# Band attention: probability transposes split into two 64-row halves, with a re-laid `prob_t` and new evacuation copies

A Trainium2 kernel in raw Bass, reviewed for correctness before it was run.

## The reference

~~~python
import math
import jax
import jax.numpy as jnp
from jax import lax
import numpy as np
D_MODEL = 1024
BATCH = 1
SEQ = 2048
DEPTH = 2
CHUNK = 64
HEAD_DIM = 64
RMS_EPS = 1e-6
ATTN_SCALE = HEAD_DIM ** -0.5
A_HEADS = 4
A_V_DIM = 2 * HEAD_DIM
A_QK = A_HEADS * 2 * HEAD_DIM
A_WIDTH = A_HEADS * A_V_DIM
A_Q_BLOCK = 128
B_HEADS = 8
B_KV_HEADS = 2
B_GROUP = B_HEADS // B_KV_HEADS
B_WIDTH = B_HEADS * HEAD_DIM
B_KV = B_KV_HEADS * HEAD_DIM
WINDOW = 128
WINDOW_CHUNKS = WINDOW // CHUNK
T5_BUCKETS = 32
T5_MAX_DIST = 128
C_HEADS = 16
C_WIDTH = C_HEADS * HEAD_DIM
C_LEFT_CHUNKS = 8
C_BAND = (C_LEFT_CHUNKS + 1) * CHUNK
C_REL_CLIP = 128
EVEN_SIZES = (A_QK, A_QK, A_WIDTH, A_WIDTH, B_WIDTH, B_KV, B_KV, B_WIDTH)
EVEN_IN = 2 * A_QK + 2 * A_WIDTH + 2 * B_WIDTH + 2 * B_KV
EVEN_OUT = A_WIDTH + B_WIDTH
ODD_IN = 4 * C_WIDTH
N_EVEN = (DEPTH + 1) // 2
N_ODD = DEPTH // 2
kernel_name = 'chunk_causal_hybrid_diffattn_swa_chunkattn'
def rms_norm(x, g):
    xf = x.astype(jnp.float32)
    y = xf * lax.rsqrt(jnp.mean(xf * xf, axis=-1, keepdims=True) + RMS_EPS)
    return (y * g.astype(jnp.float32)).astype(x.dtype)
def t5_bucket(rel):
    nb = T5_BUCKETS // 2
    max_exact = nb // 2
    ret = jnp.where(rel > 0, nb, 0)
    n = jnp.abs(rel)
    nf = jnp.maximum(n, 1).astype(jnp.float32)
    large = max_exact + (jnp.log(nf / max_exact) / math.log(T5_MAX_DIST / max_exact)
                         * (nb - max_exact)).astype(jnp.int32)
    large = jnp.minimum(large, nb - 1)
    return ret + jnp.where(n < max_exact, n, large)
def diff_attention(q, k, v, bias_table, lam_p, subln_g, lam_init):
    bsz, seq = q.shape[0], q.shape[1]
    nblk = seq // A_Q_BLOCK
    q = q.transpose(0, 2, 3, 1, 4)
    k = k.transpose(0, 2, 3, 1, 4)
    v = v.transpose(0, 2, 1, 3)
    lp = lam_p.astype(jnp.float32)
    lam = jnp.exp(jnp.sum(lp[0] * lp[1])) - jnp.exp(jnp.sum(lp[2] * lp[3])) + lam_init
    qb = q.reshape(bsz, A_HEADS, 2, nblk, A_Q_BLOCK, HEAD_DIM).transpose(3, 0, 1, 2, 4, 5)
    kpos = jnp.arange(seq)
    def block(args):
        qi, i = args
        qpos = i * A_Q_BLOCK + jnp.arange(A_Q_BLOCK)
        rel = kpos[None, :] - qpos[:, None]
        bias = bias_table[t5_bucket(rel)].astype(jnp.float32).transpose(2, 0, 1)[:, None]
        allowed = (kpos[None, :] // CHUNK) <= (qpos[:, None] // CHUNK)
        s = jnp.einsum('bhmqd,bhmkd->bhmqk', qi, k,
                       preferred_element_type=jnp.float32) * ATTN_SCALE + bias
        p = jax.nn.softmax(jnp.where(allowed, s, -jnp.inf), axis=-1)
        attn = p[:, :, 0] - lam * p[:, :, 1]
        return jnp.einsum('bhqk,bhkd->bhqd', attn.astype(v.dtype), v)
    o = lax.map(block, (qb, jnp.arange(nblk)))
    o = o.transpose(1, 0, 3, 2, 4).reshape(bsz, seq, A_HEADS, A_V_DIM)
    o = rms_norm(o, subln_g) * (1.0 - lam_init)
    return o.reshape(bsz, seq, A_WIDTH)
def swa_sink_attention(q, k, v, bias_table, sinks):
    bsz, seq = q.shape[0], q.shape[1]
    nc = seq // CHUNK
    pad = (WINDOW_CHUNKS - 1) * CHUNK
    qc = q.reshape(bsz, nc, CHUNK, B_KV_HEADS, B_GROUP, HEAD_DIM)
    def band(t):
        tp = jnp.pad(t, ((0, 0), (pad, 0), (0, 0), (0, 0))).reshape(
            bsz, nc + WINDOW_CHUNKS - 1, CHUNK, B_KV_HEADS, HEAD_DIM)
        return jnp.concatenate([tp[:, j:j + nc] for j in range(WINDOW_CHUNKS)], axis=2)
    kb, vb = band(k), band(v)
    koff = jnp.arange(WINDOW) - pad
    rel = koff[None, :] - jnp.arange(CHUNK)[:, None]
    bias = bias_table[t5_bucket(rel)].astype(jnp.float32).transpose(2, 0, 1).reshape(
        B_KV_HEADS, B_GROUP, 1, CHUNK, WINDOW)
    valid = (jnp.arange(nc)[:, None] * CHUNK + koff[None, :]) >= 0
    s = jnp.einsum('bcqhgd,bckhd->bhgcqk', qc, kb,
                   preferred_element_type=jnp.float32) * ATTN_SCALE + bias
    s = jnp.where(valid[:, None, :], s, -jnp.inf)
    sink = jnp.broadcast_to(sinks.astype(jnp.float32).reshape(1, B_KV_HEADS, B_GROUP, 1, 1, 1),
                            s.shape[:-1] + (1,))
    p = jax.nn.softmax(jnp.concatenate([s, sink], axis=-1), axis=-1)[..., :WINDOW]
    o = jnp.einsum('bhgcqk,bckhd->bcqhgd', p.astype(v.dtype), vb)
    return o.reshape(bsz, seq, B_WIDTH)
def chunk_attention(q, k, v, rel_table):
    bsz, seq = q.shape[0], q.shape[1]
    nc = seq // CHUNK
    pad = C_LEFT_CHUNKS * CHUNK
    qc = q.reshape(bsz, nc, CHUNK, C_HEADS, HEAD_DIM).transpose(1, 0, 3, 2, 4)
    kp = jnp.pad(k, ((0, 0), (pad, 0), (0, 0), (0, 0))).transpose(0, 2, 1, 3)
    vp = jnp.pad(v, ((0, 0), (pad, 0), (0, 0), (0, 0))).transpose(0, 2, 1, 3)
    koff = jnp.arange(C_BAND) - pad
    rel = jnp.clip(koff[None, :] - jnp.arange(CHUNK)[:, None], -C_REL_CLIP, C_REL_CLIP) + C_REL_CLIP
    bias = rel_table[:, rel].astype(jnp.float32)
    def one_chunk(args):
        qi, c = args
        start = c * CHUNK
        kb = lax.dynamic_slice_in_dim(kp, start, C_BAND, axis=2)
        vb = lax.dynamic_slice_in_dim(vp, start, C_BAND, axis=2)
        s = jnp.einsum('bhqd,bhkd->bhqk', qi, kb,
                       preferred_element_type=jnp.float32) * ATTN_SCALE + bias
        s = jnp.where((start + koff) >= 0, s, -jnp.inf)
        p = jax.nn.softmax(s, axis=-1)
        return jnp.einsum('bhqk,bhkd->bhqd', p.astype(vb.dtype), vb)
    o = lax.map(one_chunk, (qc, jnp.arange(nc)))
    return o.transpose(1, 0, 3, 2, 4).reshape(bsz, seq, C_WIDTH)
def setup_inputs(seed: int = 0) -> dict:
    key = jax.random.key(seed)
    ks = jax.random.split(key, 12)
    def nrm(k, shape, scale):
        return jax.random.normal(k, shape, jnp.float32) * scale
    return {
        'x': nrm(ks[0], (BATCH, SEQ, D_MODEL), 1.0),
        'norm_g': 1.0 + nrm(ks[1], (DEPTH, D_MODEL), 0.02),
        'final_g': 1.0 + nrm(ks[2], (D_MODEL,), 0.02),
        't5_table': nrm(ks[3], (T5_BUCKETS, A_HEADS + B_HEADS), 0.2),
        'w_in_even': nrm(ks[4], (N_EVEN, D_MODEL, EVEN_IN), D_MODEL ** -0.5),
        'w_out_even': nrm(ks[5], (N_EVEN, EVEN_OUT, D_MODEL), EVEN_OUT ** -0.5),
        'lam_params': nrm(ks[6], (N_EVEN, 4, HEAD_DIM), 0.1),
        'subln_g': 1.0 + nrm(ks[7], (N_EVEN, A_V_DIM), 0.02),
        'sinks': nrm(ks[8], (N_EVEN, B_HEADS), 0.5),
        'w_in_odd': nrm(ks[9], (N_ODD, D_MODEL, ODD_IN), D_MODEL ** -0.5),
        'w_out_odd': nrm(ks[10], (N_ODD, C_WIDTH, D_MODEL), C_WIDTH ** -0.5),
        'c_rel_bias': nrm(ks[11], (N_ODD, C_HEADS, 2 * C_REL_CLIP + 1), 0.2),
    }
def reference(x, norm_g, final_g, t5_table, w_in_even, w_out_even, lam_params,
              subln_g, sinks, w_in_odd, w_out_odd, c_rel_bias):
    bsz, seq = x.shape[0], x.shape[1]
    even_splits = np.cumsum(EVEN_SIZES)[:-1].tolist()
    for layer in range(DEPTH):
        i = layer // 2
        h = rms_norm(x, norm_g[layer])
        if layer % 2 == 0:
            u = h @ w_in_even[i]
            aq, ak, av, ag, bq, bk, bv, bg = jnp.split(u, even_splits, axis=-1)
            lam_init = 0.8 - 0.6 * math.exp(-0.3 * layer)
            a_out = diff_attention(
                aq.reshape(bsz, seq, A_HEADS, 2, HEAD_DIM),
                ak.reshape(bsz, seq, A_HEADS, 2, HEAD_DIM),
                av.reshape(bsz, seq, A_HEADS, A_V_DIM),
                t5_table[:, :A_HEADS], lam_params[i], subln_g[i], lam_init)
            b_out = swa_sink_attention(
                bq.reshape(bsz, seq, B_HEADS, HEAD_DIM),
                bk.reshape(bsz, seq, B_KV_HEADS, HEAD_DIM),
                bv.reshape(bsz, seq, B_KV_HEADS, HEAD_DIM),
                t5_table[:, A_HEADS:], sinks[i])
            mixed = jnp.concatenate([a_out * jax.nn.silu(ag), b_out * jax.nn.silu(bg)], axis=-1)
            y = mixed @ w_out_even[i]
        else:
            u = h @ w_in_odd[i]
            cq, ck, cv, cg = jnp.split(u, 4, axis=-1)
            c_out = chunk_attention(
                cq.reshape(bsz, seq, C_HEADS, HEAD_DIM),
                ck.reshape(bsz, seq, C_HEADS, HEAD_DIM),
                cv.reshape(bsz, seq, C_HEADS, HEAD_DIM),
                c_rel_bias[i])
            y = (c_out * jax.nn.silu(cg)) @ w_out_odd[i]
        x = x + y
    return rms_norm(x, final_g)
_drawn_inputs = setup_inputs
def setup_inputs(seed=0):
    import zlib
    import numpy as np
    out = dict(_drawn_inputs(seed))
    spreads = {}
    factors = {'norm_g': 4.019, 'final_g': 7.758, 'subln_g': 8.0, 'sinks': 64.0, 'c_rel_bias': 7.612}
    for name, (base, spread) in spreads.items():
        noise = np.random.default_rng([zlib.crc32(name.encode()), seed]).standard_normal(out[name].shape)
        drawn = base * np.exp(spread * noise) if base else spread * noise
        out[name] = jnp.asarray(drawn.astype(out[name].dtype))
    for name, factor in factors.items():
        out[name] = (out[name] * factor).astype(out[name].dtype)
    return out
~~~

## The kernel before

This version passed the check below.

Parts that the change does not touch are left out, as marked.

~~~python
from contextlib import ExitStack
import concourse.bass as bass
from concourse import mybir
F32 = mybir.dt.float32
F32R = mybir.dt.float32r
ALU = mybir.AluOpType
ACT = mybir.ActivationFunctionType
AX = mybir.AxisListType
P = 128
SEQ, D = 2048, 1024
KC = D // P
TILES = SEQ // P
BLK = 512
NBLK = SEQ // BLK
TPB = BLK // P
HD = 64
EPS = 1e-6
SCALE = HD ** -0.5
A_HEADS, B_HEADS, B_GROUP, C_HEADS = 4, 8, 4, 16
BUCKETS, MAX_DIST = 32, 128
CLIP = 128
LAM_INIT = 0.2
MASKED = 1.0e30
HIGHEST = 3.0e38
NEAR = 2 * P
REL = 383
ROW = 384
SLAB = 256
# ... lines 29 to 51 left out
class Stage:
# ... lines 53 to 58 left out
    def sb(self, name, shape, dt=F32):
        return self.ctx.enter_context(self.nc.sbuf_tensor(f"{self.name}_{name}", shape, dt))
    def ps(self, name, shape):
        return self.ctx.enter_context(self.nc.psum_tensor(f"{self.name}_{name}", shape, F32))
    def sem(self, name):
        self.semaphores.append(self.ctx.enter_context(self.nc.semaphore(f"{self.name}_{name}")))
# ... lines 65 to 67 left out
def project(nc, before, name, keep, x_dram, g_dram, w_dram, w_loaded, blocks, slabs, scr, src=None, ready=None):
    with ExitStack() as ctx:
        st = Stage(nc, ctx, name, before)
        norm = g_dram is not None
        HK, HT = KC // 2, BLK
        PASSES = SEQ // (2 * HT)
# ... lines 74 to 87 left out
        XS = 4
# ... lines 89 to 121 left out
        N = len(slabs)
        G = PASSES * N
        PAIRS = TPB
        PREP = TILES // PASSES if norm else 0
        QUADS = ((0, 0), (1, 1), (1, 0), (0, 1))
# ... lines 127 to 151 left out
        V = len(vs) // PASSES
        TAKEN = (2, 4, 5, 6)
        MADE = (1, 4, 5, 6, 8, 10, 11)
# ... lines 155 to 164 left out
        def _(pool):
# ... lines 166 to 209 left out
            if norm:
                nc.gpsimd.memset(keep["ident"][:, :], 0.0).then_inc(ident_set, 1)
                pool.wait_ge(ident_set, 1)
                nc.gpsimd.affine_select(out=keep["ident"][:, :], in_=keep["ident"][:, :], compare_op=ALU.not_equal,
# ... lines 214 to 236 left out
        def _(sp):
# ... lines 238 to 270 left out
            def spread_row(r):
# ... lines 272 to 274 left out
                rows = bass.AP(tensor=one.tensor, offset=one.offset, ap=[[REL, heads], [0, P], [1, REL]])
                sp.dma_start(scr[("skew_a", "skew_b", "skew_c")[r]][:, :, 0:REL], rows).then_inc(rows_spread, 16)
            def store(n):
                (kind, factor, dest, at), first = block_of(n)
# ... lines 279 to 289 left out
                else:
                    sp.wait_ge(act_done, n + 1)
                    values = hi_out[:, buf, :].bitcast(F32).rearrange("p (t c) -> p t c", c=P)
                    for part, sem in enumerate(halves):
# ... lines 294 to 297 left out
                        else:
                            sp.dma_start(scr[dest][at // HD + part][:, first // P:first // P + TPB, :],
                                         values[:, :, part * HD:(part + 1) * HD]).then_inc(sem, 16)
            for b in range(2 * PAIRS):
                if ready is None or b >= 2:
# ... lines 303 to 331 left out
        def _(act):
# ... lines 333 to 385 left out
            def leave(n):
# ... lines 387 to 391 left out
                if kind == "v":
                    act.wait_ge(v_turned, v_index[n] + 1)
                    nc.scalar.activation(hi_out[:, buf, :].bitcast(F32), turned[v_index[n] % 2][:, :, :].rearrange("p t c -> p (t c)"), ACT.Copy).then_inc(act_done, 1)
                    return
                act.wait_ge(taken, taken_at(n))
# ... lines 397 to 466 left out
        def _(dve):
# ... lines 468 to 528 left out
            def fill_last():
                nc.vector.tensor_copy(row_c[:, 0:CLIP - 1], tab_c[:, 0:1].to_broadcast([C_HEADS, CLIP - 1]))
                chained(nc.vector.tensor_copy(row_c[:, CLIP - 1:REL], tab_c[:, 0:REL - CLIP + 1]))
                far = BUCKETS // 2 - 1
                nc.vector.tensor_scalar(row_a, row_a, tab_a[:, far:far + 1], -1.0, ALU.subtract, ALU.mult).then_inc(rows_set, 1)
                nc.vector.tensor_scalar(row_b, row_b, -1.0, None, ALU.mult).then_inc(rows_set, 1)
                nc.vector.tensor_scalar(row_c, row_c, tab_c[:, 0:1], -1.0, ALU.subtract, ALU.mult).then_inc(rows_set, 1)
# ... lines 536 to 623 left out
        def _(pe):
            def turn(q):
# ... lines 626 to 633 left out
                for side in range(2):
# ... lines 635 to 642 left out
                    for half in range(2):
                        bank = bank_of(q, 2 * side + half)
                        for c in range(HK):
                            at = (half * HK + c) * P
                            last = nc.tensor.transpose(bank[:, c, :], x_buf[u % XS][:, at:at + P], keep["ident"][:, :])
                        last.then_inc(x_turned, 1)
            def turn_values(n):
                i = v_index[n]
# ... lines 651 to 655 left out
                for t in range(TPB):
                    last = nc.tensor.transpose(turned[i % 2][:, t, :], full_out[:, n % 2, t * P:(t + 1) * P], keep["ident"][:, :])
                last.then_inc(v_turned, 1)
            def operand_ready(p, o):
                q = (p + 1) * PAIRS - 1
# ... lines 661 to 664 left out
            def product(e, k):
# ... lines 666 to 688 left out
                for c in range(HK):
                    for wt, at in ((w_hi, a_hi), (w_hi, a_lo), (w_lo, a_hi)):
                        last = nc.tensor.matmul(bank[:, :], wt[:, k, c, :], at[:, k, c, :], start=starts and step == 0, stop=step == 3 * HK - 1, skip_group_check=True)
                        step += 1
                last.then_inc(mm_done, 1)
            if norm:
                pe.wait_ge(ident_set, 2)
# ... lines 696 to 718 left out
        return st
def skewed(rows, first, heads):
    one = rows[first:first + 1, 0:1, P - 1:P]
    return bass.AP(tensor=one.tensor, offset=one.offset, ap=[[ROW - 1, P], [P * ROW, heads], [1, NEAR]])
def diff_attn(nc, before, keep, scr, ssq, share, after):
    with ExitStack() as ctx:
# ... lines 725 to 731 left out
        PART = 2 * BLK
# ... lines 733 to 737 left out
        SLOTS = 2 * TPB
# ... lines 739 to 746 left out
        RING = 3
# ... lines 748 to 756 left out
        LOADS = 13
        steps = [(h, i) for h in range(A_HEADS) for i in range(TILES)]
        G = len(steps)
# ... lines 760 to 780 left out
        def load_map(eng, h, m, n):
# ... lines 782 to 785 left out
            for part_, at, other in ((scr["qh"], 0, HD), (scr["ql"], HD, 0)):
                eng.dma_start(k_sb[b][m][at:at + HD, cols].bitcast(F32), part_[k_at:k_at + HD, cols]).then_inc(loaded, 16)
                eng.dma_start(q_sb[b][m][0][at:at + HD, cols].bitcast(F32), part_[q_at:q_at + HD, cols]).then_inc(loaded, 16)
                eng.dma_start(q_sb[b][m][1][other:other + HD, cols].bitcast(F32), part_[q_at:q_at + HD, cols]).then_inc(loaded, 16)
        @block.sync
        def _(sp):
# ... lines 792 to 816 left out
        def _(pool):
# ... lines 818 to 821 left out
            pool.wait_ge(bias_loaded, 16)
            nc.gpsimd.memset(bias[0:HD, :, PART - HD:PART], MASKED).then_inc(mask_set, 1)
            pool.wait_ge(mask_set, 3)
            pool.wait_ge(pv_done, TILES)
            after.fill_bias(pool)
        @block.tensor
        def _(pe):
            def qk(g, m):
# ... lines 830 to 832 left out
                for n, at, tiles in parts[g, m]:
                    if n >= RING:
                        pe.wait_ge(moved, n - RING + 1)
                    for first in range(0, tiles, TPB):
                        some = min(TPB, tiles - first)
                        for s in range(2):
                            q = q_sb[h % 2][m][s][:, i * P:(i + 1) * P]
                            last = nc.tensor.matmul(logits[n % RING][:, first * P:(first + some) * P], q,
                                                    k_sb[h % 2][m][:, (at + first) * P:(at + first + some) * P], start=s == 0, stop=s == 1)
                    last.then_inc(qk_done, 1)
            left = [0, 0]
            def turned_free():
# ... lines 845 to 848 left out
            def transposes(g, k):
# ... lines 850 to 854 left out
                for t in range(tiles):
                    last = nc.tensor.transpose(turned[:, t * P:(t + 1) * P], prob[0][g % 3][:, (at + t) * P:(at + t + 1) * P], keep["ident"][:, :])
                last.then_inc(turned_done, 1)
                left[0] = n + 1
            def out_transposes(n):
                pe.wait_ge(out_done, TPB * (n + 1))
                turned_free()
                for t in range(TPB):
                    last = nc.tensor.transpose(turned[:, t * P:(t + 1) * P], out[:, (n * TPB + t) % SLOTS, :], keep["ident"][:, :])
                last.then_inc(out_turned, 1)
                left[1] = n + 1
            def pv(g, k):
# ... lines 867 to 875 left out
                if k == len(turns[g]) - 1:
                    last.then_inc(pv_done, 1)
            for g in range(G + 5):
                if g < G:
# ... lines 880 to 890 left out
        def _(dve):
# ... lines 892 to 896 left out
            def maxima(g, m):
# ... lines 898 to 910 left out
                dve.wait_ge(qk_done, n + 1)
                nc.vector.tensor_tensor_reduce(out=to[:, at * P:(at + tiles) * P], in0=logits[n % RING][:, 0:tiles * P], in1=bias[:, h, PART - tiles * P:PART],
                                               scale=1.0, scalar=start, op0=ALU.add, op1=ALU.min, accum_out=neg_max[:, j:j + 1]).then_inc(moved, 1)
            def difference(g):
                dve.wait_ge(exp_done, 2 * g + 2)
                sums = row_sum[:, g % 2, :]
                link(nc.vector.reciprocal(inv_sum[:, g % 8, :], sums))
                link(nc.vector.scalar_tensor_tensor(out=ratio[:, :], in0=sums[:, 0:1], scalar=keep["nlam"][:, 0:1],
                                                    in1=inv_sum[:, g % 8, 1:2], op0=ALU.mult, op1=ALU.mult))
                for n, at, tiles in diffs[g]:
                    cols = slice(at * P, (at + tiles) * P)
                    nc.vector.scalar_tensor_tensor(out=prob[0][g % 3][:, cols], in0=prob[1][g % 2][:, cols], scalar=ratio[:, 0:1],
                                                   in1=prob[0][g % 3][:, cols], op0=ALU.mult, op1=ALU.add).then_inc(diff_done, 1)
            def output(g):
                dve.wait_ge(pv_done, g + 1)
# ... lines 926 to 940 left out
        def _(act):
            def exponentials(g, m):
                h, i = steps[g]
                j = (2 * g + m) % 4
                act.wait_ge(moved, parts[g, m][-1][0] + 1)
                p = prob[m][g % (3 - m)][:, 0:(i + 1) * P]
                nc.scalar.activation(p, p, ACT.Exp, bias=neg_max[:, j:j + 1], scale=-1.0, accum_out=row_sum[:, g % 2, m:m + 1]).then_inc(exp_done, 1)
            def leave(g, k):
                if k >= len(turns[g]):
                    return
                if k == 0 and g >= 2:
                    act.wait_ge(pv_done, g - 1)
                n, at, tiles = turns[g][k]
                act.wait_ge(turned_done, n + 1)
                nc.scalar.activation(prob_t[:, g % 2, at * P:(at + tiles) * P], turned[:, 0:tiles * P], ACT.Copy).then_inc(prob_t_done, 1)
            def out_leaves(n):
                act.wait_ge(out_turned, n + 1)
                if n >= 2:
                    act.wait_ge(stored[n % 2], 16 * (n // 2))
                nc.scalar.activation(out_t[:, n % 2, :], turned[:, :], ACT.Copy, scale=keep["sub_g"][:, 0:1]).then_inc(out_left, 1)
            def squares(g):
                h, i = steps[g]
# ... lines 963 to 983 left out
class SmallReady:
    def __init__(self, nc, ctx, keep, scr, share):
        self.nc, self.keep, self.scr, self.share = nc, keep, scr, share
        self.v_flat = ctx.enter_context(nc.sbuf_tensor("ready_v", [P, SEQ], F32))
        self.v_sb = self.v_flat[:, :].rearrange("p (h t d) -> p h t d", h=2, d=HD)
        self.bias = ctx.enter_context(nc.sbuf_tensor("ready_bias", [P, B_HEADS, NEAR + 1], F32))
        self.loaded, self.keys_loaded, self.bias_loaded, self.masked = (
            ctx.enter_context(nc.semaphore(f"ready_{x}")) for x in ("loaded", "keys_loaded", "bias_loaded", "masked"))
        self.LOADED, self.KEYS_LOADED = 16 * 9, 16 * 4
    def load_keys(self, sp, b, loaded):
        for x, part in enumerate((self.scr["qh"], self.scr["ql"])):
            for at in (0, HD):
                row = 3 * A_W + b * HD
                sp.dma_start(self.share[4 * b + 2 + x][at:at + HD, :].bitcast(F32), part[row:row + HD, :]).then_inc(loaded, 16)
    def load(self, sp):
        self.load_keys(sp, 0, self.loaded)
        for b in range(2):
            for x, part in enumerate((self.scr["qh"], self.scr["ql"])):
                row = 2 * A_W + b * P
                sp.dma_start(self.share[4 * b + x].bitcast(F32), part[row:row + P, :]).then_inc(self.loaded, 16)
# ... lines 1004 to 1006 left out
    def fill_bias(self, pool):
# ... lines 1008 to 1011 left out
        pool.wait_ge(self.bias_loaded, 16)
        nc.gpsimd.memset(bias[0:HD, :, NEAR - HD:NEAR], MASKED).then_inc(masked, 1)
        pool.wait_ge(masked, 2)
        nc.gpsimd.memset(bias[0:HD, :, 0:HD], MASKED).then_inc(masked, 1)
        pool.wait_ge(masked, 3)
        nc.gpsimd.memset(bias[HD:P, :, 0:P], MASKED).then_inc(masked, 1)
        pool.wait_ge(masked, 4)
class SecondReady:
    def __init__(self, nc, ctx, w_dram, w_loaded):
        self.x = ctx.enter_context(nc.sbuf_tensor("ready_x", [P, 2, D], F32, side="right"))
        self.w = ctx.enter_context(nc.sbuf_tensor("ready_w", [P, KC * SLAB], F32, side="right"))
        self.x_loaded = [ctx.enter_context(nc.semaphore(f"ready_x{i}")) for i in range(4)]
        self.w_v, self.w_loaded = w_dram.rearrange("(c p) n -> p c n", p=P), w_loaded
    def load_tiles(self, sp, tiles):
        for b, t in enumerate((TPB, 0)):
            sp.dma_start(self.x[:, b, :], tiles[t]).then_inc(self.x_loaded[b], 16)
    def load_weights(self, pool):
        pool.dma_start(self.w[:, :].rearrange("p (c n) -> p c n", c=KC), self.w_v[:, :, 0:SLAB]).then_inc(self.w_loaded, 16)
class OutputReady:
    def __init__(self, nc, ctx, name, scr, heads, blocks):
        def sb(what, shape):
            return ctx.enter_context(nc.sbuf_tensor(f"{name}_{what}", shape, F32, side="right"))
        self.nc, self.heads, self.earlier = nc, heads, KC - heads // 2
        self.o, self.g = ([blocks[2 * b + x].bitcast(F32).rearrange("p a (c t) -> p (a c) t", t=BLK) for b in range(2)] for x in (0, 1))
        self.wide = sb("wide", [P, 2, KC, P])
        self.sums, self.inv_sums = sb("sums", [P, heads, TILES]), sb("inv_sums", [P, heads, TILES])
        self.inverted, self.widened = (ctx.enter_context(nc.semaphore(f"{name}_{x}")) for x in ("inverted", "widened"))
        self.tile_loaded = [ctx.enter_context(nc.semaphore(f"{name}_tile_loaded{i}")) for i in range(TPB)]
        self.stored = [ctx.enter_context(nc.semaphore(f"{name}_stored{i}")) for i in range(2)]
        self.ot, self.gt = (scr[x].rearrange("(c p) t -> p c t", p=P) for x in ("ot", "gt"))
    def load(self, sp):
        for i in range(TPB):
            for buf, part in ((self.o[0], self.ot), (self.g[0], self.gt)):
                sp.dma_start(buf[:, :, i * P:(i + 1) * P], part[:, :, i * P:(i + 1) * P]).then_inc(self.tile_loaded[i], 16)
    def widen(self, t, rms):
        nc, n = self.nc, self.earlier
        if n:
            nc.gpsimd.tensor_copy(self.wide[:, t % 2, 0:n, :], rms[:, :, t:t + 1].to_broadcast([P, n, P])).then_inc(self.widened, 1)
        nc.gpsimd.tensor_copy(self.wide[:, t % 2, n:KC, :].rearrange("p c (h d) -> p (c h) d", d=HD),
                              self.inv_sums[:, :, t:t + 1].to_broadcast([P, self.heads, HD])).then_inc(self.widened, 1)
def band_attn(nc, before, name, keep, scr, heads, back, q_row, k_row, group, v_dram, skew, o_row, sinks, w_dram, w_loaded, w_hi, w_lo, post, share, ready=None, ssq=None, rms=None):
    with ExitStack() as ctx:
        st = Stage(nc, ctx, name, before)
        q_sb = [[share[4 * b + x] for x in range(2)] for b in range(2)]
        k_sb = [[share[4 * b + 2 + x] for x in range(2)] for b in range(2)]
        v_sb = st.sb("v", [P, 2, 2, TILES, HD]) if ready is None else ready.v_sb
        sums = post.sums
        WIDE = (back + 1) * P
        SPARE = 1 if sinks else 0
        MAIN = 4
        bias = st.sb("bias", [P, 4, WIDE]) if ready is None else ready.bias
        prob = st.sb("prob", [P, 4, WIDE + SPARE])
        prob_t = st.sb("prob_t", [P, 4, WIDE])
        o_out = st.sb("o_out", [P, 2, BLK])
        neg_max = st.sb("neg_max", [P, 4])
        logits = [st.ps(f"logits{i}", [P, 2 * BLK]) for i in range(2)]
        END = BLK + NEAR
        turned = st.ps("turned", [P, 2, BLK])
        turned_far = st.ps("turned_far", [P, BLK])
        o_ps = st.ps("o", [P, BLK])
        HALVES = 2
        HALF = SEQ // HALVES
        pair_loaded = [st.sems(f"pair_loaded{b}_", HALVES) for b in range(2)]
        FIRST = ((0, NEAR), (NEAR, 3 * NEAR), (3 * NEAR, SEQ))
        first_loaded = st.sems("first_loaded", len(FIRST))
        v_loaded = [st.sems(f"v_loaded{b}_", HALVES) for b in range(2)]
        bias_loaded = st.sems("bias_loaded", 2)
        bias_masked, bias_set = (st.sem(x) for x in ("bias_masked", "bias_set"))
        qk_done, max_done, exp_done, zero_set, pv_done, o_done = (
            st.sem(x) for x in ("qk_done", "max_done", "exp_done", "zero_set", "pv_done", "o_done"))
        pair_turned, main_copied, far_copied = (st.sem(x) for x in ("pair_turned", "main_copied", "far_copied"))
        stored = post.stored
        W_PART = P
        w_raw = st.sb("w_raw", [P, KC, W_PART])
        w_hi_done, w_lo_done = (st.sem(x) for x in ("w_hi_done", "w_lo_done"))
        w_v = w_dram.rearrange("(c p) n -> p c n", p=P)
        HP = heads // 2
        PAIRS = HP * TILES
        GROUP = 4
        STORES = TILES // GROUP
        LOADS = 4 if ready is None else 2
        own_from = 1 if ready is None else 2
        def k_set(hp):
            return hp % 2 if group == 1 else 2 * hp // group
        def loads(hp):
            return (hp - own_from) // 2 + 1
        def width(s):
            return min(s % TILES, back) + 1
        def full(s):
            return min(width(s), MAIN)
        fars = [sum(width(e) > MAIN for e in range(s)) for s in range(PAIRS + 1)]
        if ssq is not None:
            mean, root = st.sb("mean", [P, A_HEADS, TILES]), st.sb("root", [P, A_HEADS, TILES])
# ... lines 1105 to 1108 left out
        def first_piece(eng, n, x):
            cols = slice(*FIRST[n])
            part = scr[("qh", "ql")[x]]
            eng.dma_start(q_sb[0][x][:, cols].bitcast(F32), part[q_row:q_row + P, cols]).then_inc(first_loaded[n], 16)
            eng.dma_start(k_sb[0][x][:, cols].bitcast(F32), part[k_row:k_row + P, cols]).then_inc(first_loaded[n], 16)
            if x == 0:
                tiles = slice(FIRST[n][0] // P, FIRST[n][1] // P)
                eng.dma_start(v_sb[:, 0, :, tiles, :], values(0, tiles)).then_inc(first_loaded[n], 16)
        def load_qk(eng, hp, n):
            b, cols, loaded = hp % 2, slice(n * HALF, (n + 1) * HALF), pair_loaded[hp % 2][n]
            for x, part in enumerate((scr["qh"], scr["ql"])):
                eng.dma_start(q_sb[b][x][:, cols].bitcast(F32), part[q_row + hp * P:q_row + (hp + 1) * P, cols]).then_inc(loaded, 16)
                if ready is None:
                    eng.dma_start(k_sb[b][x][:, cols].bitcast(F32), part[k_row + hp * P:k_row + (hp + 1) * P, cols]).then_inc(loaded, 16)
        def load_v(eng, hp, n):
            tiles = slice(n * HALF // P, (n + 1) * HALF // P)
            eng.dma_start(v_sb[:, hp % 2, :, tiles, :], values(hp, tiles)).then_inc(v_loaded[hp % 2][n], 16)
        @block.sync
        def _(sp):
            if ready is None:
                for n in range(len(FIRST)):
                    first_piece(sp, n, 0)
                for n in range(HALVES):
# ... lines 1132 to 1135 left out
            def store(hp, r):
                n = STORES * hp + r
                sp.wait_ge(o_done, n + 1)
                rows = slice(o_row + hp * P, o_row + (hp + 1) * P)
                sp.dma_start(scr["ot"][rows, r * BLK:(r + 1) * BLK], o_out[:, n % 2, :]).then_inc(stored[n % 2], 16)
            for hp in range(HP):
                for r in range(STORES):
# ... lines 1143 to 1157 left out
        def _(pool):
# ... lines 1159 to 1164 left out
            def load_bias(hp):
                if hp >= 2:
                    pool.wait_ge(max_done, 2 * TILES * (hp - 1))
                two = slice(2 * (hp % 2), 2 * (hp % 2) + 2)
                pool.dma_start(bias[:, two, WIDE - NEAR:WIDE], skewed(skew, 2 * hp, 2)).then_inc(bias_loaded[hp % 2], 16)
            def finish_bias(hp):
                pool.wait_ge(bias_loaded[hp % 2], 16 * (hp // 2 + 1))
                two = slice(2 * (hp % 2), 2 * (hp % 2) + 2)
                nc.gpsimd.memset(bias[0:HD, two, WIDE - HD:WIDE], MASKED).then_inc(bias_set, 1)
                pool.wait_ge(bias_set, hp + 1)
            if ready is None:
                load_bias(0)
                load_bias(1)
                mask(nc.gpsimd.memset(bias[:, :, 0:WIDE - NEAR], 0.0))
                mask(nc.gpsimd.memset(bias[HD:P, :, 0:HD], MASKED))
                finish_bias(0)
                finish_bias(1)
                pool.wait_ge(first_loaded[-1], 16 * (LOADS + 1))
            def weights(n):
                cols = slice(n * W_PART, (n + 1) * W_PART)
                if n >= 1:
                    pool.wait_ge(w_lo_done, n)
# ... lines 1187 to 1199 left out
            post.widen(1, rms)
        @block.tensor
        def _(pe):
            def qk(s):
                hp, i = divmod(s, TILES)
                b, kb, w = hp % 2, k_set(hp), width(s)
                if ready is not None:
                    if s == 0:
                        pe.wait_ge(ready.loaded, ready.LOADED)
                elif hp == 0:
                    for n, (lo, hi) in enumerate(FIRST):
                        if i == lo // P:
                            pe.wait_ge(first_loaded[n], 16 * (LOADS + 1))
                if hp >= own_from and i % (TILES // HALVES) == 0:
                    pe.wait_ge(pair_loaded[b][i // (TILES // HALVES)], 16 * LOADS * loads(hp))
                if ready is not None and hp == 2 and i == 0:
                    pe.wait_ge(ready.keys_loaded, ready.KEYS_LOADED)
                if s >= 1:
                    pe.wait_ge(max_done, 2 * s)
                cuts = [(END - w * P, BLK, i - w + 1)] if w > 2 else []
                near = min(w, 2)
                cuts.append((END - near * P, END, i - near + 1))
                for lo, hi, tile in cuts:
                    for n, (x, y) in enumerate(((0, 0), (0, 1), (1, 0))):
                        for half in range(2):
                            rows = slice(half * HD, (half + 1) * HD)
                            last = nc.tensor.matmul(logits[half][:, lo:hi], q_sb[b][x][rows, i * P:(i + 1) * P],
                                                    k_sb[kb][y][rows, tile * P:tile * P + hi - lo], start=n == 0, stop=n == 2)
                last.then_inc(qk_done, 1)
            def transposes(s):
                if s >= 1:
                    pe.wait_ge(main_copied, s)
                    if fars[s] > fars[s - 1]:
                        pe.wait_ge(far_copied, fars[s])
                for half in range(2):
                    j = 2 * s + half
                    pe.wait_ge(exp_done, j + 1)
                    for t in range(full(s)):
                        last = nc.tensor.transpose(turned[:, half, t * P:(t + 1) * P], prob[:, j % 4, t * P:(t + 1) * P], keep["ident"][:, :])
                    for t in range(MAIN, width(s)):
                        last = nc.tensor.transpose(turned_far[:, half * P:(half + 1) * P], prob[:, j % 4, t * P:(t + 1) * P], keep["ident"][:, :])
                last.then_inc(pair_turned, 1)
            def pv(s):
                hp, i = divmod(s, TILES)
                pe.wait_ge(main_copied, s + 1)
                if fars[s + 1] > fars[s]:
                    pe.wait_ge(far_copied, fars[s + 1])
                if s % GROUP == 0 and s >= GROUP:
                    pe.wait_ge(o_done, s // GROUP)
                if ready is None and hp >= own_from and i % (TILES // HALVES) == 0:
                    pe.wait_ge(v_loaded[hp % 2][i // (TILES // HALVES)], 16 * loads(hp))
                at = s % GROUP * P
                w = width(s)
                for t in range(w):
                    for half in range(2):
                        v = v_sb[:, hp % 2, half, i - w + 1 + t, :] if ready is None else v_sb[:, k_set(hp), i - w + 1 + t, :]
                        last = nc.tensor.matmul(o_ps[half * HD:(half + 1) * HD, at:at + P], v,
                                                prob_t[:, (2 * s + half) % 4, t * P:(t + 1) * P], start=t == 0, stop=t == w - 1)
                last.then_inc(pv_done, 1)
            if sinks:
                pe.wait_ge(zero_set, len(logits))
            for s in range(PAIRS + 2):
                if s < PAIRS:
                    qk(s)
                if 1 <= s <= PAIRS:
                    transposes(s - 1)
                if s >= 2:
                    pv(s - 2)
        @block.vector
        def _(dve):
            links = [0]
            def link(ins):
                links[0] += 1
                ins.then_inc(rms_done, 1)
                dve.wait_ge(rms_done, links[0])
            if ssq is not None:
                nc.vector.tensor_scalar(mean[:, :, :], ssq[:, :, :], 1.0 / P, EPS, ALU.mult, ALU.add).then_inc(mean_done, 1)
            if sinks:
                for s_ps in logits:
                    nc.vector.memset(s_ps[:, END:END + 1], 0.0).then_inc(zero_set, 1)
                dve.wait_ge(zero_set, 2)
            def maximum(s, half):
                hp, i = divmod(s, TILES)
                j, n = (2 * s + half) % 4, width(s) * P
                if i == 0 and half == 0 and ready is None:
                    dve.wait_ge(bias_set, hp + 1)
                if s >= 2 and half == 0:
                    dve.wait_ge(pair_turned, s - 1)
                dve.wait_ge(qk_done, s + 1)
                b = 2 * (hp % 2) + half if ready is None else 2 * hp + half
                nc.vector.tensor_tensor_reduce(out=prob[:, j, 0:n + SPARE], in0=logits[half][:, END - n:END + SPARE], in1=bias[:, b, WIDE - n:WIDE + SPARE],
                                               scale=1.0, scalar=HIGHEST, op0=ALU.add, op1=ALU.min, accum_out=neg_max[:, j:j + 1]).then_inc(max_done, 1)
            def main_leaves(s):
                dve.wait_ge(pair_turned, s + 1)
                if s >= 2:
                    dve.wait_ge(pv_done, s - 1)
                j, n = 2 * s % 4, full(s) * P
                nc.vector.tensor_copy(prob_t[:, j:j + 2, 0:n], turned[:, :, 0:n]).then_inc(main_copied, 1)
            for s in range(PAIRS + 1):
                if s < PAIRS:
                    maximum(s, 0)
                    maximum(s, 1)
                if s >= 1:
                    main_leaves(s - 1)
            if ssq is not None:
                dve.wait_ge(root_done, 1)
                link(nc.vector.reciprocal(rms[:, :, :], root[:, :, :]))
                sharpen(nc, link, rms[:, :, :], mean[:, :, :], root[:, :, :])
            dve.wait_ge(exp_done, 2 * PAIRS)
            nc.vector.reciprocal(post.inv_sums[:, :, :], sums[:, :, :]).then_inc(post.inverted, 1)
        @block.scalar
        def _(act):
            def exponential(s, half):
                hp, i = divmod(s, TILES)
                j = (2 * s + half) % 4
                act.wait_ge(max_done, 2 * s + half + 1)
                p = prob[:, j, 0:width(s) * P + SPARE]
                nc.scalar.activation(p, p, ACT.Exp, bias=neg_max[:, j:j + 1], scale=-1.0,
                                     accum_out=sums[:, 2 * hp + half, i:i + 1]).then_inc(exp_done, 1)
            def output_leaves(n):
                act.wait_ge(pv_done, (n + 1) * GROUP)
                if n >= 2:
                    act.wait_ge(stored[n % 2], 16 * (n // 2))
                nc.scalar.activation(o_out[:, n % 2, :], o_ps[:, :], ACT.Copy).then_inc(o_done, 1)
            def far_leaves(s):
                act.wait_ge(pair_turned, s + 1)
                if s >= 2:
                    act.wait_ge(pv_done, s - 1)
                j = 2 * s % 4
                nc.scalar.copy(prob_t[:, j:j + 2, MAIN * P:WIDE], turned_far[:, 0:2 * P].rearrange("p (a c) -> p a c", c=P)).then_inc(far_copied, 1)
            if ready is None:
                for n in range(len(FIRST)):
                    first_piece(act, n, 1)
            for s in range(PAIRS + 2):
                if s < PAIRS:
                    exponential(s, 0)
                    exponential(s, 1)
                if 1 <= s <= PAIRS and width(s - 1) > MAIN:
                    far_leaves(s - 1)
                if s == PAIRS and ssq is not None:
                    act.wait_ge(mean_done, 1)
                    nc.scalar.activation(root[:, :, :], mean[:, :, :], ACT.Sqrt).then_inc(root_done, 1)
                if s >= 2 and (s - 2) % GROUP == GROUP - 1:
                    output_leaves((s - 2) // GROUP)
        return st
def output(nc, before, name, keep, scr, x_dram, w_hi, w_lo, y_dram, norm_dram, gain_dram, post, rms=None, after=None):
    with ExitStack() as ctx:
        st = Stage(nc, ctx, name, before)
        o_sb, g_sb = post.o, post.g
        m_hi = st.sb("m_hi", [P, 2, KC, P], F32R)
        m_lo = st.sb("m_lo", [P, 2, KC, P], F32R)
        gated, mix = st.sb("gated", [P, KC, P]), st.sb("mix", [P, KC, P])
        x_sb = st.sb("x", [P, 2, D])
        y_sb = st.sb("y", [P, 2, D])
        n_sb = st.sb("n", [P, 2, D])
        gain = st.sb("gain", [P, D])
        ssq, mean, root, inv = (st.sb(x, [P, TILES]) for x in ("ssq", "mean", "root", "inv"))
        acc = [st.ps(f"acc{i}", [P, BLK]) for i in range(4)]
        junk = st.ps("junk", [P, D])
        spread = st.ps("spread", [P, KC, P])
# ... lines 1360 to 1427 left out
        def _(dve):
# ... lines 1429 to 1433 left out
            def split(t):
# ... lines 1435 to 1437 left out
                elif t % TPB == 0:
                    dve.wait_ge(blk_loaded[b % 2], 32 * ((b + 1) // 2))
                tokens = slice(t % TPB * P, (t % TPB + 1) * P)
                dve.wait_ge(spread_done, t + 1)
                nc.vector.tensor_tensor(gated[:, :, :], g_sb[b % 2][:, :, tokens], spread[:, :, :], ALU.mult).then_inc(scaled, 1)
# ... lines 1443 to 1448 left out
            for t in range(TILES):
# ... lines 1450 to 1456 left out
                for half in range(2):
                    u = 2 * t + half
                    dve.wait_ge(mm_done, u + 1)
                    cols = slice(half * BLK, (half + 1) * BLK)
                    nc.vector.tensor_tensor(y_sb[:, t % 2, cols], acc[u % 4][:, :], x_sb[:, t % 2, cols], ALU.add).then_inc(y_done, 1)
                dve.wait_ge(sq_done, t + 1)
# ... lines 1463 to 1466 left out
                nc.vector.scalar_tensor_tensor(out=n_sb[:, t % 2, :], in0=y_sb[:, t % 2, :], scalar=inv[:, t:t + 1],
                                               in1=gain[:, :], op0=ALU.mult, op1=ALU.mult).then_inc(normed, 1)
        @block.tensor
        def _(pe):
            def spreads(t):
# ... lines 1472 to 1474 left out
                for c in range(KC):
                    last = nc.tensor.transpose(spread[:, c, :], post.wide[:, t % 2, c, :], keep["ident"][:, :])
                last.then_inc(spread_done, 1)
            spreads(0)
            for t in range(TILES):
# ... lines 1480 to 1482 left out
                for half in range(2):
# ... lines 1484 to 1487 left out
                    for c in range(KC):
                        for mt, wt in ((m_hi, w_hi), (m_lo, w_hi), (m_hi, w_lo)):
                            last = nc.tensor.matmul(acc[u % 4][:, :], mt[:, t % 2, c, :], wt[:, c, half * BLK:(half + 1) * BLK],
                                                    start=step == 0, stop=step == 3 * KC - 1)
                            step += 1
                    last.then_inc(mm_done, 1)
        return st
A_W = A_HEADS * 2 * HD
BK_COL = 5 * A_W
B_KV = B_HEADS // B_GROUP * HD
BV_COL = BK_COL + B_KV
BG_COL = BV_COL + B_KV
C_W = C_HEADS * HD
def trunk(nc, src, out):
    scr = {name: nc.dram_tensor(f"scr_{name}", shape, dt, kind="Internal").ap() for name, shape, dt in (
# ... lines 1503 to 1506 left out
    with ExitStack() as ctx:
        keep = {name: ctx.enter_context(nc.sbuf_tensor(f"keep_{name}", shape, F32)) for name, shape in (
            ("ident", [P, P]), ("sink", [P, B_HEADS]), ("sub_g", [P, 1]), ("nlam", [P, 1]))}
        w_loaded = [ctx.enter_context(nc.semaphore(f"w_loaded{i}")) for i in range(6)]
        x, norm_g = src["x"][0], src["norm_g"]
        def out_weights(where, name):
            return [where.enter_context(nc.sbuf_tensor(f"{name}_{part}", [P, KC, D], F32R, side="right")) for part in ("hi", "lo")]
# ... lines 1514 to 1521 left out
        ssq, rms = (ctx.enter_context(nc.sbuf_tensor(name, [P, A_HEADS, TILES], F32)) for name in ("ssq_a", "rms_a"))
        with ExitStack() as later:
            with ExitStack() as both:
                low = both.enter_context(nc.sbuf_tensor("share0_low", [P, 6, SEQ], F32R))
                mid = ExitStack()
                with ExitStack() as near:
# ... lines 1528 to 1532 left out
                    high = mid.enter_context(nc.sbuf_tensor("share0_high", [P, 2, SEQ], F32R, side="right"))
# ... lines 1534 to 1541 left out
        with ExitStack() as mid:
            whole = mid.enter_context(nc.sbuf_tensor("share1", [P, 8, SEQ], F32R))
# ... lines 1544 to 1548 left out
NAMES = ("x", "norm_g", "final_g", "t5_table", "w_in_even", "w_out_even", "lam_params",
         "subln_g", "sinks", "w_in_odd", "w_out_odd", "c_rel_bias")
def kernel(**inputs):
# ... lines 1552 to 1556 left out
    src = {name: nc.dram_tensor(f"in_{name}", arrays[f"in_{name}"].shape, F32, kind="ExternalInput").ap() for name in NAMES}
    out = nc.dram_tensor("out", (1, SEQ, D), F32, kind="ExternalOutput").ap()
# ... lines 1559 to 1562 left out
~~~

## The change

The change turns each 128x128 probability tile as two 64-row pieces, one on array rows 0–63 and one on rows 64–127, so that the two row tiles of TensorE can work at the same time. Upper-half results go to the first bank of `turned` and lower-half results to the second. The fifth ("far") key tile is scheduled at different steps for the two halves, because both halves share the bank of `turned_far`. `prob_t` becomes `[buffer, key tile, head, query]`, and the VectorE and ScalarE copies put the two query halves back together on the way out of PSUM.

~~~diff
--- before.py
+++ after.py
@@ -1060,9 +1060,9 @@
         SPARE = 1 if sinks else 0
         MAIN = 4
         bias = st.sb("bias", [P, 4, WIDE]) if ready is None else ready.bias
         prob = st.sb("prob", [P, 4, WIDE + SPARE])
-        prob_t = st.sb("prob_t", [P, 4, WIDE])
+        prob_t = st.sb("prob_t", [P, 2, back + 1, 2, P])
         o_out = st.sb("o_out", [P, 2, BLK])
         neg_max = st.sb("neg_max", [P, 4])
         logits = [st.ps(f"logits{i}", [P, 2 * BLK]) for i in range(2)]
         END = BLK + NEAR
@@ -1230,15 +1230,18 @@
                 if s >= 1:
                     pe.wait_ge(main_copied, s)
                     if fars[s] > fars[s - 1]:
                         pe.wait_ge(far_copied, fars[s])
-                for half in range(2):
-                    j = 2 * s + half
-                    pe.wait_ge(exp_done, j + 1)
-                    for t in range(full(s)):
-                        last = nc.tensor.transpose(turned[:, half, t * P:(t + 1) * P], prob[:, j % 4, t * P:(t + 1) * P], keep["ident"][:, :])
-                    for t in range(MAIN, width(s)):
-                        last = nc.tensor.transpose(turned_far[:, half * P:(half + 1) * P], prob[:, j % 4, t * P:(t + 1) * P], keep["ident"][:, :])
+                main = [[(a, t) for t in range(full(s))] for a in range(2)]
+                far = [[(a, t) for t in range(MAIN, width(s))] for a in range(2)]
+                upper, lower = main[0] + main[1] + far[0] + far[1], far[0] + main[0] + far[1] + main[1]
+                for n in range(len(upper)):
+                    for part, (a, t) in enumerate((upper[n], lower[n])):
+                        if part == 0 and n in (0, full(s)):
+                            pe.wait_ge(exp_done, 2 * s + a + 1)
+                        rows = slice(part * HD, (part + 1) * HD)
+                        to = turned[:, part, (2 * t + a) * HD:(2 * t + a + 1) * HD] if t < MAIN else turned_far[:, (2 * part + a) * HD:(2 * part + a + 1) * HD]
+                        last = nc.tensor.transpose(to, prob[rows, (2 * s + a) % 4, t * P:(t + 1) * P], keep["ident"][rows, rows])
                 last.then_inc(pair_turned, 1)
             def pv(s):
                 hp, i = divmod(s, TILES)
                 pe.wait_ge(main_copied, s + 1)
@@ -1253,9 +1256,9 @@
                 for t in range(w):
                     for half in range(2):
                         v = v_sb[:, hp % 2, half, i - w + 1 + t, :] if ready is None else v_sb[:, k_set(hp), i - w + 1 + t, :]
                         last = nc.tensor.matmul(o_ps[half * HD:(half + 1) * HD, at:at + P], v,
-                                                prob_t[:, (2 * s + half) % 4, t * P:(t + 1) * P], start=t == 0, stop=t == w - 1)
+                                                prob_t[:, s % 2, t, half, :], start=t == 0, stop=t == w - 1)
                 last.then_inc(pv_done, 1)
             if sinks:
                 pe.wait_ge(zero_set, len(logits))
             for s in range(PAIRS + 2):
@@ -1292,10 +1295,11 @@
             def main_leaves(s):
                 dve.wait_ge(pair_turned, s + 1)
                 if s >= 2:
                     dve.wait_ge(pv_done, s - 1)
-                j, n = 2 * s % 4, full(s) * P
-                nc.vector.tensor_copy(prob_t[:, j:j + 2, 0:n], turned[:, :, 0:n]).then_inc(main_copied, 1)
+                n = full(s)
+                nc.vector.tensor_copy(prob_t[:, s % 2, 0:n, :, :].rearrange("p t a (r q) -> p r (t a) q", r=2),
+                                      turned[:, :, 0:n * P].rearrange("p r (x q) -> p r x q", q=HD)).then_inc(main_copied, 1)
             for s in range(PAIRS + 1):
                 if s < PAIRS:
                     maximum(s, 0)
                     maximum(s, 1)
@@ -1324,10 +1328,10 @@
             def far_leaves(s):
                 act.wait_ge(pair_turned, s + 1)
                 if s >= 2:
                     act.wait_ge(pv_done, s - 1)
-                j = 2 * s % 4
-                nc.scalar.copy(prob_t[:, j:j + 2, MAIN * P:WIDE], turned_far[:, 0:2 * P].rearrange("p (a c) -> p a c", c=P)).then_inc(far_copied, 1)
+                nc.scalar.copy(prob_t[:, s % 2, MAIN, :, :].rearrange("p a (r q) -> p r a q", r=2),
+                               turned_far[:, 0:2 * P].rearrange("p (r a q) -> p r a q", r=2, a=2)).then_inc(far_copied, 1)
             if ready is None:
                 for n in range(len(FIRST)):
                     first_piece(act, n, 1)
             for s in range(PAIRS + 2):
~~~

## The check

The check is the build for the chip, then a run in the instruction-level simulator with its race detector on. The run must end, and the outputs must be finite and agree with the reference within bounds. The ways it can end:

A. it passes
B. a data race: two accesses to the same memory (SBUF, PSUM or DRAM) that nothing orders, a PSUM bank conflict among them
C. a semaphore race: a wait that different increments can meet, or an increment or clear that is not ordered with a wait and can change what the wait sees
D. deadlock or hang: instructions wait on each other for ever, whether the build finds the cycle, the simulator stops, or the run times out
E. NaN or inf turns up in an output or on the way
F. wrong values: finite, but they differ from the reference by more than the check allows
G. a read of memory that was never written or still holds another tile's data, or an access out of bounds
H. the build refuses the kernel: no space, an operand or instruction that the hardware rules do not allow, or a check of the builder such as low-precision accumulation
I. the chip stops the program with an error

## The review, before the run

**Row tiles and PSUM banks (most risk).** The Trainium skill's PSUM page says that two row tiles may not write one bank and quadrant at the same time. Main pieces go to `turned[:, part, ...]`. `turned` is `[P, 2, BLK]` fp32, so `part` selects the bank and paired main pieces never share one.

Both halves do share `turned_far`. At width 5, `upper` is m0 ×4, m1 ×4, f0, f1, with far at n=8 and 9. `lower` is f0, m0 ×4, f1, m1 ×4, with far at n=0 and 5. In issue order the lower far writes are instructions 1 and 11, and the upper ones are 16 and 18. Four other transposes lie between 11 and 16, and TensorE matmuls start and complete in program order. Across steps, `pv` and `qk` lie between two calls. At widths 1 to 4 there is no far piece.

**Completion.** `last.then_inc(pair_turned, 1)` sits on the final lower piece. The skill's TensorE page states that concurrent row-tile matmuls finish in program order. `qk` already relies on this, with alternating `rows` and one increment on the last matmul. The count stays one per step.

**Waits on `exp_done`.** The wait runs at part 0 for n=0 (a=0, value 2s+1) and n=`full(s)` (a=1, value 2s+2). Lower pieces with a=1 begin at n=`full(s)` plus the far count, which is 4+1=5 at width 5 and `full(s)` otherwise. That is never before the second wait. Lower f0 at n=0 needs only a=0. At width 1 the waits fall at n=0 and 1.

**Layout.**
- A main piece puts `prob[r*64+q, a, t*128+k]` at `turned[k, r, (2t+a)*64+q]`. The last column is (2·3+1+1)·64 = 512, exactly one bank.
- `main_leaves` views the source as `p r x q` with x = 2n. It views the destination as `p r (t a) q` with steps 64, 128, 1. The merge `(t a)` is legal because the step of t, 256, is twice the step of a, 128. Both shapes are `[128, 2, 2n, 64]`, and n is now a tile count, used as `n * P` on the source.
- The far piece sits at column (2r+a)·64, which matches `"p (r a q) -> p r a q"` over 256 columns. The destination `prob_t[:, s % 2, MAIN, :, :]` exists for `back` = 4. Narrower bands never reach it.
- `pv` reads `prob_t[:, s % 2, t, half, :]`, a contiguous 128 queries in original order.

**Reuse of buffers.**
- `prob_t` keeps two buffers. Both copies wait for `pv_done` ≥ s−1, so `pv(s-2)` has finished. `pv(s)` waits for `main_copied` and, when wide, `far_copied`. VectorE writes t 0..3 and ScalarE writes t=4, which are disjoint.
- `turned` is rewritten after `main_copied` ≥ s, and `turned_far` after `far_copied` ≥ `fars[s]`. Neither wait changed.
- `prob` is overwritten by `maximum(s, 0)` only after `pair_turned` ≥ s−1, which covers every piece of `transposes(s-2)`.

**Operand rules.** Data and identity both start at partition 0 or 64. `keep["ident"][rows, rows]` is a true 64x64 identity in each case. The output is `[128, 64]`, as expected for a `[64, 128]` input. `qk` already uses 64-row operands at partition 64, though in float32r; an fp32 transpose on a half-row tile is new here. SBUF size is unchanged: 2·(back+1)·2·P = 4·WIDE. PSUM stays at 4+2+1+1 = 8 banks. The copies have three free dimensions.

**Uninitialised reads and numerics.** Each step reads only the `w` tiles that it wrote. The several transposes in one bank each overwrite and never accumulate. An fp32 transpose through an identity moves values unchanged, so results should match the earlier version.

**Deadlock.** Exponentials for step s need `max_done`, and those maxima need `qk(s)` and `pair_turned` ≥ s−1. None of these needs `transposes(s)`, so no cycle appears.

**Least trust:** the shared `turned_far` bank under two row tiles, and whether the builder accepts the half-row fp32 transpose. The spacing of the far pieces closes the first, and the `qk` precedent largely closes the second.

A 87%, B 4%, C 1%, D 1%, E 1%, F 2%, G 1%, H 3%, I 0%.

Forecast: A

## The result

The version failed with a data race.

~~~text
PsumBankConflict: PSUM bank conflict (core 0): PE WRITE(c_turned_far) and the earlier PE WRITE(c_turned_far) both use PSUM bank 6, partitions 0-31, and nothing orders them: the earlier instruction is PE instruction #9276 and engine PE is only synchronized with PE instructions through #9246. PSUM collision: two Tensor Engine matmuls from different row tiles (stationary operands at SBUF partitions 64 and 0, tiling mode 64x128) write the same PSUM bank quadrant (partitions 0-127 and 0-127) without ordering. The PE array runs different row tiles of one tiling mode concurrently; on trn2 this is NRT error 1004 (PSUM_COLLISION) at 4 or more fp32 columns per matmul and silently wrong sums at 1-2 columns. Order the two with a semaphore wait, or put them on different banks. (neuron-cc's scheduler fences such pairs, in a pass concourse does not run; Tile serializes the accesses to each PSUM bank.)
Prior Instruction I-23491 :  PE Matmult out=[dt.float32@c_turned_far_set+192:[[512, 128], [1, 64]]] in=[dt.float32@keep_ident_set+8256:[[128, 64], [1, 64]], dt.float32@c_prob_set+164992:[[2560, 64], [1, 128]]] start_tensor_calc=True stop_tensor_calc=True is_transpose=True tile_size=(64, 128) tile_position=(64, 0) 
Current Instruction I-23496 :  PE Matmult out=[dt.float32@c_turned_far_set:[[512, 128], [1, 64]]] in=[dt.float32@keep_ident_set:[[128, 64], [1, 64]], dt.float32@c_prob_set+512:[[2560, 64], [1, 128]]] start_tensor_calc=True stop_tensor_calc=True is_transpose=True tile_size=(64, 128) tile_position=(0, 0) 
~~~

## The repair

A later version passed the same check. Against the failing version:

~~~diff
--- before.py
+++ after.py
@@ -1073,19 +1073,19 @@
         HALF = SEQ // HALVES
         pair_loaded = [st.sems(f"pair_loaded{b}_", HALVES) for b in range(2)]
         FIRST = ((0, NEAR), (NEAR, 3 * NEAR), (3 * NEAR, SEQ))
         first_loaded = st.sems("first_loaded", len(FIRST))
         v_loaded = [st.sems(f"v_loaded{b}_", HALVES) for b in range(2)]
         bias_loaded = st.sems("bias_loaded", 2)
         bias_masked, bias_set = (st.sem(x) for x in ("bias_masked", "bias_set"))
         qk_done, max_done, exp_done, zero_set, pv_done, o_done = (
             st.sem(x) for x in ("qk_done", "max_done", "exp_done", "zero_set", "pv_done", "o_done"))
-        pair_turned, main_copied, far_copied = (st.sem(x) for x in ("pair_turned", "main_copied", "far_copied"))
+        pair_turned, far_begun, main_copied, far_copied = (st.sem(x) for x in ("pair_turned", "far_begun", "main_copied", "far_copied"))
         stored = post.stored
         W_PART = P
         w_raw = st.sb("w_raw", [P, KC, W_PART])
         w_hi_done, w_lo_done = (st.sem(x) for x in ("w_hi_done", "w_lo_done"))
         w_v = w_dram.rearrange("(c p) n -> p c n", p=P)
         HP = heads // 2
         PAIRS = HP * TILES
         GROUP = 4
         STORES = TILES // GROUP
@@ -1227,26 +1227,31 @@
                                                     k_sb[kb][y][rows, tile * P:tile * P + hi - lo], start=n == 0, stop=n == 2)
                 last.then_inc(qk_done, 1)
             def transposes(s):
                 if s >= 1:
                     pe.wait_ge(main_copied, s)
                     if fars[s] > fars[s - 1]:
                         pe.wait_ge(far_copied, fars[s])
                 main = [[(a, t) for t in range(full(s))] for a in range(2)]
                 far = [[(a, t) for t in range(MAIN, width(s))] for a in range(2)]
-                upper, lower = main[0] + main[1] + far[0] + far[1], far[0] + main[0] + far[1] + main[1]
+                upper, lower = main[0] + main[1] + far[0] + far[1], far[0] + far[1] + main[0] + main[1]
+                pe.wait_ge(exp_done, 2 * s + (2 if far[0] else 1))
                 for n in range(len(upper)):
+                    if n == full(s):
+                        pe.wait_ge(exp_done, 2 * s + 2)
+                    if far[0] and n == 2 * MAIN:
+                        pe.wait_ge(far_begun, fars[s + 1])
                     for part, (a, t) in enumerate((upper[n], lower[n])):
-                        if part == 0 and n in (0, full(s)):
-                            pe.wait_ge(exp_done, 2 * s + a + 1)
                         rows = slice(part * HD, (part + 1) * HD)
                         to = turned[:, part, (2 * t + a) * HD:(2 * t + a + 1) * HD] if t < MAIN else turned_far[:, (2 * part + a) * HD:(2 * part + a + 1) * HD]
                         last = nc.tensor.transpose(to, prob[rows, (2 * s + a) % 4, t * P:(t + 1) * P], keep["ident"][rows, rows])
+                    if far[0] and n == 1:
+                        last.then_inc(far_begun, 1)
                 last.then_inc(pair_turned, 1)
             def pv(s):
                 hp, i = divmod(s, TILES)
                 pe.wait_ge(main_copied, s + 1)
                 if fars[s + 1] > fars[s]:
                     pe.wait_ge(far_copied, fars[s + 1])
                 if s % GROUP == 0 and s >= GROUP:
                     pe.wait_ge(o_done, s // GROUP)
                 if ready is None and hp >= own_from and i % (TILES // HALVES) == 0:
~~~

## Which parts matter

Each of these was run through the same check:

- only the part of the repair at lines 1082 to 1082 (from `pair_turned, main_copied, far_copied = (st.sem(x) for x in ("pair_turn`) of the failing version: failed with a data race, as before
- the repair without its part at lines 1236 to 1240 (from `upper, lower = main[0] + main[1] + far[0] + far[1], far[0] + main[0] +`) of the failing version: failed with a data race, as before
- the repair without its part at lines 1244 to 1244 (from `last.then_inc(pair_turned, 1)`) of the failing version: deadlocked ("DeadlockException: Deadlock detected! / simulate(): machine quiescent with 40 timeline(s) still parked — deadlock: /   core 0 I-23076: parked on SemWait { wait: SyncWait { sync_type: semaphore, id: 111, ant_name: Some("c_o_done"), wait_mode: sem_ge_imm, wait_value: Some(1), wait_reg: None }, receive_overhead_ns: 0 }")

## Why

**The fault.** Each probability tile is now turned as two 64-row pieces, on two row tiles of TensorE. Main pieces go to `turned[:, part, ...]`, one bank for each half. Both halves of the fifth tile go to `turned_far`, which is a single bank:

`turned_far[:, (2 * part + a) * HD:(2 * part + a + 1) * HD]`

The columns differ, but a conflict is judged by bank and quadrant. The output has 128 partitions, so all four quadrants are shared. The code tries to keep the halves apart by list order alone:

`upper, lower = main[0] + main[1] + far[0] + far[1], far[0] + main[0] + far[1] + main[1]`

**Order of events.** At width 5 the lower far pieces stand at n=0 and n=5, the upper ones at n=8 and n=9. An upper piece is issued at index 2n and a lower one at 2n+1. Lower f1 is therefore index 11 and upper f0 is index 16, with four transposes between them and no wait.

The message names this pair. The prior write is at column 192, which is part 1, a=1, with tile position (64, 0). The current write is at column 0, which is part 0, a=0, with tile position (0, 0). The ids I-23491 and I-23496 are five apart.

The `prob` offsets give slots 1 and 0 at t=4, so `s` is even. The first wide step is s=4. There, counting matmuls and transposes only, going back from index 11:
- 11 earlier transposes of this step,
- 12 matmuls of `qk(5)`,
- 6 matmuls of `pv(2)`,
- then the last transpose of `transposes(3)`, 30 back.

That equals #9276 minus #9246. It fits `pe.wait_ge(main_copied, s)`, which through `pair_turned` covers `transposes(3)` and nothing later.

**What repairs it.** Three pieces act together.
- `pe.wait_ge(far_begun, fars[s + 1])` stands before n == 2 * MAIN, the first upper far piece. It is the ordering that was missing.
- `last.then_inc(far_begun, 1)` at n == 1 fires when lower f1 completes. There is one increment per wide step, and `fars[s + 1]` counts the wide steps up to and including s.
- The new `lower` order puts both lower far pieces at n=0 and n=1, so that this increment follows both.

Lower f1 now comes early, so `pe.wait_ge(exp_done, 2 * s + (2 if far[0] else 1))` must cover both heads at once in a wide step. This follows from the reorder and does not itself remove the race.

**What the runs decide.** Declaring the semaphore alone leaves the race. Without lines 1236 to 1240 the increment exists but the old order stays and nothing waits, so the race returns.

Without the increment the kernel deadlocks. In PE order the wait in `transposes(4)` stands before `pv(3)`. Nothing raises `far_begun`, so `pv(3)` never runs and `pv_done` stops at 3. `output_leaves(0)` needs 4, so `o_done` never reaches 1. The quoted parked wait on `c_o_done` ≥ 1 is thus a consequence.

This is a cure and not a silencing: the second row tile starts on the bank only after the first has completed there.

**Not settled.** The old `lower` order with an increment after its second far piece was not run. Nor was a separate bank for each half. The runs do not show why the tool names lower f1 and not the equally unordered lower f0. The re-laid `prob_t` and its copies have no part in the fault, since the repair leaves them alone and passes.

## On a chip

Harm is possible on a chip: the Trainium skill's PSUM page reports that two TensorE writes from different row tiles into one bank and quadrant at the same time raise error 1004 at four or more fp32 columns, and these write 64 each. Whether four intervening transposes would keep the two writes apart in time is not shown, and no chip run is given.

## The review in hindsight

The review found the right bank, the right rule and the right instruction indices, then dismissed the case. The step that failed is "Four other transposes lie between 11 and 16, and TensorE matmuls start and complete in program order."

Program order of starts and ends was taken as proof that two writes cannot be in progress together. It is not: the Trainium skill's TensorE page describes row tiles starting about 4 ns apart and overlapping, with ends still in order. The spacing of four instructions was never turned into a guarantee. The PSUM page leaves that synchronization to software.

The loop shows the gap before any run. From n=5 to n=9 of a wide step it holds no `wait_ge` at all. The only increment after the lower far pieces is `pair_turned`, at the very end.

"`qk` already relies on this" was said of the completion increment, where it holds; it is no precedent for the bank. In `qk` each half writes `logits[half]`, a tensor of its own, so its row tiles never share a bank. Within `band_attn`, `turned_far` was the one place where they did.

The checks of layout, counts and buffer reuse hold, as the repair leaves those lines unchanged and passes.

## What to carry to other kernels

When a 128-row transpose or matmul is split into row tiles, list for each PSUM bank which row tiles write it. Where two of one tiling mode write the same quadrant of it, look between them for an explicit drain on TensorE or a semaphore wait that cannot be met before the earlier row tile's writes there have completed; a wait on something else, such as `exp_done` here, distance in the issue order and in-order completion do not count, and disjoint columns do not help. An engine may need to wait on its own increment, attached to the last write of the first row tile, and a wait added without its increment deadlocks.
